# A change to a kernel

A Trainium2 kernel in raw Bass. Each change is traced through the code before it is run; then its result is given, and at the end why.

## The inputs

From the reference program:

~~~python
D_MODEL = 1024
BATCH = 1
SEQ = 256
DEPTH = 1
CHUNK = 64
Q_BLOCK = 128
HEAD_DIM = 64
D_MIX = D_MODEL
SB_HEADS = 8
SB_WIDTH = SB_HEADS * HEAD_DIM
RW_WIDTH = D_MIX - SB_WIDTH
RW_HEADS = RW_WIDTH // HEAD_DIM
DECAY_LORA = 64
AAA_LORA = 64
GATE_LORA = 128
RW_PROJ = 3 * RW_WIDTH + DECAY_LORA + AAA_LORA + GATE_LORA
PROJ_WIDTH = 3 * SB_WIDTH + RW_PROJ
D_FF = 2816
FFN_HALF = 0.5
RMS_EPS = 1e-6
LNX_EPS = 64e-5
GRID_W = 64
CTX_LEN = 256
A_HEADS = 8
A_KV_HEADS = 2
A_GROUPS = A_HEADS // A_KV_HEADS
B_HEADS = 8
B_KV_HEADS = 2
B_GROUPS = B_HEADS // B_KV_HEADS
WINDOW = 128
BLOCK = 128
ROPE_THETA = 10000.0
CONV_WIDTH = 3
LN_EPS = 1e-5
QK_EPS = 1e-6
N_MOD = 6
DEEPNORM_ALPHA = (2.0 * DEPTH) ** 0.25
DEEPNORM_BETA = (8.0 * DEPTH) ** -0.25
OFF_QA = 0
OFF_KA = OFF_QA + A_HEADS * HEAD_DIM
OFF_VA = OFF_KA + A_KV_HEADS * HEAD_DIM
OFF_QB = OFF_VA + A_KV_HEADS * HEAD_DIM
OFF_KB = OFF_QB + B_HEADS * HEAD_DIM
OFF_VB = OFF_KB + B_KV_HEADS * HEAD_DIM
def setup_inputs(seed=0):
    out = dict(first_inputs(seed))
    for name, value in second_inputs(seed + 1).items():
        if name != "x":
            out[name + "_2"] = value
    return out
def setup_inputs(seed=0):
    import zlib
    import numpy as np
    out = dict(_drawn_inputs(seed))
    spreads = {}
    factors = {'sb_q_norm': 4.313,
     'sb_k_norm': 4.529,
     'rw_w2': 6.397,
     'rw_a0': 4.218,
     'rw_k_k': 5.569,
     'rw_k_a': 3.489,
     'rw_ln_w': 4.018,
     'rw_ln_b': 8.0,
     'norm_ffn2': 3.541,
     'ctx_2': 8.0,
     'c_ctx_2': 5.106,
     'b_mod_2': 6.092,
     'b_in_2': 8.0,
     'attn_sink_2': 8.0,
     'q_norm_g_2': 8.0,
     'k_norm_g_2': 8.0,
     'w_branch_b_2': 3.617,
     'ln1_b_2': 2.872,
     'conv_b_2': 8.0,
     'ln2_b_2': 2.851}
    for name, (base, spread) in spreads.items():
        noise = np.random.default_rng([zlib.crc32(name.encode()), seed]).standard_normal(out[name].shape)
        drawn = base * np.exp(spread * noise) if base else spread * noise
        out[name] = jnp.asarray(drawn.astype(out[name].dtype))
    for name, factor in factors.items():
        out[name] = (out[name] * factor).astype(out[name].dtype)
    return out
~~~

## The kernel

This version passes the check below. Parts that the changes do not touch are left out, as marked.

~~~python
from contextlib import ExitStack
import concourse.bass as bass
from concourse import mybir
F32 = mybir.dt.float32
F32R = mybir.dt.float32r
BF16 = mybir.dt.bfloat16
ALU = mybir.AluOpType
ACT = mybir.ActivationFunctionType
ds = bass.ds
P = 128
SEQ = 256
TB = SEQ // P
D = 1024
KT = D // P
HALF = D // 2
D_FF = 2816
PAIRS = D_FF // (2 * P)
SLAB = 2048
RING = 3
N_FFN = 3 * PAIRS
N_WIN, N_MOD, N_OUT, N_CTX, N_WIN2, N_BRANCH = 13, 9, 4, 2, 14, 4
B_FFN1 = 0
B_WIN = B_FFN1 + N_FFN
B_MOD = B_WIN + N_WIN
B_OUT1 = B_MOD + N_MOD
B_CTX = B_OUT1 + N_OUT
B_FFN2 = B_CTX + N_CTX
B_WIN2 = B_FFN2 + N_FFN
B_BRANCH = B_WIN2 + N_WIN2
B_OUT2 = B_BRANCH + N_BRANCH
B_FFN3 = B_OUT2 + N_OUT
N_SLABS = B_FFN3 + N_FFN
N_SIDE = 6 * D // 256 - N_MOD
S_FFN1, S_WIN = B_FFN1, B_WIN
S_OUT1, S_CTX, S_FFN2, S_WIN2, S_BRANCH, S_OUT2, S_FFN3 = (
    b - N_MOD for b in (B_OUT1, B_CTX, B_FFN2, B_WIN2, B_BRANCH, B_OUT2, B_FFN3))
N_SPLIT = N_SLABS - N_MOD
RMS_EPS = 1e-6
LN_EPS = 1e-5
LNX_EPS = 64e-5
DECAY_SCALE = 0.6065306597126334
DEEPNORM_ALPHA = 2.0 ** 0.25
HEAD = 64
SCALE = HEAD ** -0.5
NEG = -1.0e30
LEAD = 1
ACTS, VECS, PARTS = 9, 12, 5
POOL_STEPS = 5
MOD_TILES = 2 * N_MOD
V = {}
# ... lines 51 to 57 stand in the diff
C_ALL = {"ident": (0, 128), "ones": (128, 128), "heads": (256, 64), "spread": (320, 512)}
N_ALL = 832
C_MIX = {"mask2": (0, 256), "lower": (256, 128), "same16": (384, 128), "only32": (512, 128), "only64": (640, 128),
         "suffix": (768, 128), "minus": (896, 128), "sbmask": (1024, 384), "sbneg": (1408, 384),
         "block": (1792, 128), "mean": (1920, 128), "chunk": (2048, 256)}
N_MIX = 2304
C_ATT = {"cos": (0, 256), "sin": (256, 256), "rot": (512, 128), "band": (640, 256)}
N_ATT = 896
N_ROW = 4 * D + 256 + 8
def build_block(nc, slabs, mods, x, ctx_t, vecs, c_all, c_mix, c_att, lora, rows, out):
    stack = ExitStack()
    with stack:
        def sb(name, shape, dt=F32, where=stack):
            return where.enter_context(nc.sbuf_tensor(name, shape, dt))
        def sem(name):
            return stack.enter_context(nc.semaphore(name))
        stage = sb("stage", [P, RING, SLAB])
        X = sb("x_res", [P, TB, D])
        HF = sb("h_full", [P, KT, SEQ])
        VEC = sb("vec", [P, N_VEC])
        CA = sb("c_all_sb", [P, N_ALL])
# ... lines 79 to 84 stand in the diff
        MODP = sb("mod_p", [P, 48, 2])
        ident = CA[:, 0:128]
        ones = CA[:, 128:256]
        def spread(j):
            return CA[0:16, 320 + j * 128:448 + j * 128]
        def heads(j):
            return CA[:, 256 + 16 * j:272 + 16 * j]
        w_mix = ExitStack()
        ANV = sb("anv", [P, TB, 8, 128], where=w_mix)
        BTOK = sb("b_tok", [P, TB, 512], where=w_mix)
        KTOK = sb("k_tok", [P, TB, 512], where=w_mix)
        VTOK = sb("v_tok", [P, TB, 512], where=w_mix)
        NR = sb("n_r", [P, 16, 256], where=w_mix)
        MB = sb("m_b", [P, 16, 256], where=w_mix)
        AU = sb("a_u", [P, TB, 8, 128], where=w_mix)
        RT = sb("r_t", [P, 4, SEQ], where=w_mix)
        w_mix.close()
        WHI = sb("w_hi", [P, RING, SLAB], F32R)
        WLO = sb("w_lo", [P, RING, SLAB], F32R)
        HHI = sb("h_hi", [P, KT, SEQ], F32R)
        HLO = sb("h_lo", [P, KT, SEQ], F32R)
        a_mix = ExitStack()
        U = sb("u", [P, 22, SEQ], where=a_mix)
        SBV = sb("sb_v", [P, TB, 512], where=a_mix)
        early = ExitStack()
        EA = sb("e_a", [P, 4, SEQ], where=early)
        ER = sb("e_r", [P, 4, SEQ], where=early)
        EI = sb("e_i", [P, 4, SEQ], where=early)
        AA = sb("aa", [P, 4, SEQ], where=early)
        KK = sb("kk", [P, 4, SEQ], where=early)
# ... lines 115 to 164 left out
        CX = sb("ctx_f", [P, KT, SEQ], where=ffn)
        CHI = sb("ctx_hi", [P, KT, SEQ], F32R, where=ffn)
        CLO = sb("ctx_lo", [P, KT, SEQ], F32R, where=ffn)
# ... lines 168 to 182 left out
        MF = sb("m_f", [P, KT, SEQ], where=att)
        MHI = sb("m_hi", [P, KT, SEQ], F32R, where=att)
        MLO = sb("m_lo", [P, KT, SEQ], F32R, where=att)
# ... lines 186 to 206 left out
        x_new = sem("x_new")
# ... lines 208 to 259 left out
        row_loaded = sem("row_loaded")
# ... lines 261 to 289 left out
        ln_normed = sem("ln_normed")
# ... lines 291 to 302 left out
        def vcol(name, j=0):
            return VEC[:, V[name] + j:V[name] + j + 1]
# ... lines 305 to 309 left out
        def _(sp):
            sp.dma_start(X[:, :, :], x.rearrange("t p n -> p t n")).then_inc(x_loaded, 16)
            sp.dma_start(VEC[:, :], vecs).then_inc(vec_loaded, 16)
# ... lines 313 to 326 left out
            sp.wait_ge(x_new, 20)
# ... lines 328 to 330 left out
        def _(pool):
# ... lines 332 to 335 left out
            def side(slot, i, acc):
                done = i * (RING * POOL_STEPS) + slot * POOL_STEPS
                pool.wait_ge(side_loaded[slot], i * 16 + 16)
                by = SC[:, :, 0:1].broadcast_to([P, KT, 256])
                w = MST[:, slot, :].rearrange("p (k n) -> p k n", k=KT)
                pool.tensor_tensor(w, w, by, ALU.mult).then_inc(side_step, 1)
                for n in range(1, POOL_STEPS - 1):
                    half = SLAB >> n
                    pool.wait_ge(side_step, done + n)
                    pool.tensor_tensor(MST[:, slot, 0:half], MST[:, slot, 0:half], MST[:, slot, half:2 * half], ALU.add)\
# ... lines 346 to 360 left out
            pool.wait_ge(x_new, 16)
            with pool.Fori(0, 6) as i:
                for par in range(2):
                    if par:
                        pool.wait_ge(hidden_done, LEAD + i * 2 + 2 * PAIRS)
                    else:
                        pool.wait_ge(hidden_done, LEAD + i * 2 + (2 * PAIRS - 1))
                    pool.tensor_copy(CW[:, par, :], VEC[:, ds(i * 32 + (V["conv"] + 16 * par), 16)]).then_inc(taps_ready, 1)
        @block.tensor
        def _(pe):
            def mm(out_ap, lhs, rhs, start):
                return pe.matmul(out_ap, lhs, rhs, start=start, stop=True, skip_group_check=True)
            def three(out_ap, w_hi, w_lo, h_high, h_low, first, swap=False):
                ins = None
                for n, (w, h) in enumerate(((w_hi, h_high), (w_hi, h_low), (w_lo, h_high))):
# ... lines 376 to 378 left out
            def columns(slot, c, out_ap, hi, lo):
                for k in range(KT):
# ... lines 381 to 384 left out
            def turn_x(src):
                for k in range(KT):
# ... lines 387 to 409 left out
            def ffn_products(q, turn, b):
# ... lines 411 to 414 left out
                with pe.Fori(0, PAIRS // 2) as i:
                    for par in range(1, 3):
                        p = i * 2 + par
                        pe.wait_ge(hidden_done, LEAD + i * 2 + (PAIRS * q + par - 1))
                        gate_up(b - 1, p, par % 2)
                        pe.wait_ge(hid_lo, i * 2 + (PAIRS * q + par))
                        pe.wait_ge(lo_ready, i * 6 + (b + 3 * par + 2))
                        down(slot_of(b + 1), 1 - par % 2)
                pe.wait_ge(hid_lo, PAIRS * q + PAIRS)
# ... lines 424 to 431 left out
            pe.wait_ge(hidden_done, LEAD + PAIRS)
# ... lines 433 to 496 left out
            def mod_slabs(first, n):
                for i in range(first, first + n):
                    slot = (B_MOD + i) % RING
                    pe.wait_ge(stage_ready[slot], 16 * ((B_MOD + i) // RING + 1))
                    for c in range(2):
                        for k in range(KT):
# ... lines 503 to 587 left out
            def unit_stage(n, lane, half):
                blk, g = half, lane
                b0, b1, b2 = 3 * lane, 3 * lane + 1, 3 * lane + 2
# ... lines 591 to 610 left out
                if n == 1:
# ... lines 612 to 615 left out
                    for i in range(4):
# ... lines 617 to 619 left out
                        to = PS[:, b2, o:o + 128] if i < 2 else PS[:, 6, 256 * lane + o:256 * lane + o + 128]
# ... lines 621 to 626 left out
                elif n == 3:
# ... lines 628 to 630 left out
                    ins = four(b2, lambda i: NR[:, 8 * half + 4 * lane + i, 0:128],
                               lambda i: VTOK[:, blk, hs[i] * 64:hs[i] * 64 + 64], 64)
                elif n == 4:
# ... lines 634 to 636 left out
                    ins = four(b2, lambda i: t[3][:, i, :], lambda i: t[4][:, i, :])
# ... lines 638 to 641 left out
                elif n == 6:
                    wait(act=5, vec=6)
                    ins = four(b2, lambda i: t[3][:, i, :], lambda i: t[5][:, i, :])
# ... lines 645 to 650 left out
                elif n in (8, 10):
                    wait(act=6 if n == 8 else 7, vec=8 if n == 8 else 10)
                    ins = four(b2, lambda i: t[1][:, i, :], lambda i: t[2][:, i, :])
# ... lines 654 to 656 left out
                else:
# ... lines 658 to 665 left out
                    for i in range(4):
                        h = hs[i]
                        pb, o = 64 * (h % 2), (h // 2 - 2 * g) * 64
                        ins = mm(PS[pb:pb + 64, b2, o:o + 64], AU[rs:rs + 64, blk, h, 0:64],
# ... lines 670 to 748 left out
            def values(s, bank, hi, lo):
                pe.wait_ge(lo_ready, s + 1)
                slot = slot_of(s)
                for t in range(TB):
                    for k in range(KT):
# ... lines 754 to 763 left out
            pe.wait_ge(x_new, 12)
# ... lines 765 to 833 left out
                    pe.wait_ge(o_scaled, i // 4 - 1)
                for par, copied in enumerate((pt_act, pt_vec)):
                    pe.wait_ge(copied, i + 1)
                    o = j * 128 + par * 64
                    for k in range(4):
                        ins = mm(PS[:, 6 + t, o:o + 64], PT[:, i % 2, par, k * P:(k + 1) * P],
                                 VALL[:, k, br * 128 + par * 64:br * 128 + par * 64 + 64], k == 0)
                ins.then_inc(pv_done, 1)
            for i in range(18):
                if i < 16:
                    score(i)
                if 1 <= i < 17:
                    turn_p(i - 1)
                if i >= 2:
                    weigh(i - 2)
            pe.wait_ge(o_scaled, 4)
            turn_x(OT)
            for half in range(2):
                for br in range(2):
                    s = S_BRANCH + 2 * half + br
                    pe.wait_ge(h_lo, 10)
                    pe.wait_ge(lo_ready, s + 1)
                    slot = slot_of(s)
                    for c in range(4):
                        o = (c % 2) * 256
                        for k in range(4):
                            a = k * 512 + c * P
                            ins = three(PS[:, 4 * half + 2 * br + c // 2, o:o + 256], WHI[:, slot, a:a + P],
                                        WLO[:, slot, a:a + P], HHI[:, 4 * br + k, :], HLO[:, 4 * br + k, :], k == 0)
# ... lines 863 to 869 stand in the diff
        def _(act):
            n_step = [0]
            def step(ins):
                n_step[0] += 1
                ins.then_inc(act_step, 1)
            def own():
                act.wait_ge(act_step, n_step[0])
            def high(base, p=0):
                slot = slot_of(base)
                act.wait_ge(stage_ready[slot], p * 16 + 16 * ((base + shift(base)) // RING + 1))
                if not (isinstance(p, int) and base + 3 * p < RING):
                    act.wait_ge(slabs_used, p * 3 + (base - RING + 1))
                act.activation(WHI[:, slot, :], stage[:, slot, :], ACT.Copy).then_inc(hi_ready, 1)
            def norm_sums(n, ready):
                for t in range(TB):
                    ready(t)
                    step(act.activation(XS[:, t, :], X[:, t, :], ACT.Square, accum_out=SM[:, t:t + 1]))
                own()
                act.activation(SM[:, 2:4], SM[:, 0:2], ACT.Sqrt, scale=1.0 / D, bias=EPS[:, 0:1]).then_inc(root, 1)
            def h_high(turn):
                for half in range(2):
                    act.wait_ge(h_full, 4 * turn + 2 * half + 2)
                    act.activation(HHI[:, 4 * half:4 * half + 4, :], HF[:, 4 * half:4 * half + 4, :], ACT.Copy)\
                       .then_inc(h_hi, 1)
            def ffn_act(q, b, tail):
                def pair(p, par, i, first=False, ahead=2):
                    k = i * 2 if i is not None else 0
                    six = 2 * i if i is not None else 0
                    if not first:
                        high(b + 3 * par + 2, six)
                    act.wait_ge(slabs_used, six * 3 + (b + 3 * par + (2 if first else 1)))
                    act.wait_ge(hidden_done, LEAD + k + max(PAIRS * q + par - 1, 0))
# ... lines 902 to 913 left out
                    if ahead:
                        high(b + 3 * par + 3, six)
# ... lines 916 to 918 left out
                    act.wait_ge(hidden_done, LEAD + k + (PAIRS * q + par + 1))
# ... lines 920 to 922 left out
                    if ahead:
                        high(b + 3 * par + 4, six)
                pair(0, 0, None, first=True)
                loops = PAIRS // 2 - (0 if tail else 1)
# ... lines 927 to 929 left out
                if not tail:
                    pair(None, PAIRS - 2, None)
                    pair(None, PAIRS - 1, None, ahead=0)
            act.wait_ge(vec_loaded, 32)
            act.activation(SC[:, :, :].rearrange("p k n -> p (k n)"), VEC[:, V["c"]:V["c"] + 16], ACT.Silu)\
# ... lines 935 to 938 left out
            for s in range(3):
                high(s)
            h_high(0)
            ffn_act(0, S_FFN1, True)
            norm_sums(1, lambda t: act.wait_ge(x_new, 2 * t + 2))
            act.wait_ge(mod_done, 1)
            act.activation(MODV[:, MOD_TILES:48, 0], PS[:, 7, 0:2 * N_SIDE], ACT.Copy).then_inc(mod_copied, 1)
            h_high(1)
            high(S_WIN + 2)
# ... lines 948 to 951 left out
            for s in range(11):
                copy_u(s)
                if s + 3 < 13:
                    high(S_WIN + s + 3)
# ... lines 956 to 1003 left out
            def softplus_tail(g):
# ... lines 1005 to 1009 left out
                own()
                step(act.activation(z, z, ACT.Exp, scale=-1.0))
                own()
# ... lines 1013 to 1017 left out
            def outputs(n):
# ... lines 1019 to 1022 left out
                own()
# ... lines 1024 to 1037 left out
            def copies(n, lane, half):
                b0, b1, b2 = 3 * lane, 3 * lane + 1, 3 * lane + 2
                t, blk, g = T[lane], half, lane
                todo = {3: [(t[3], b0), ("nv", b2)], 4: [(t[1], b1), (t[2], b2)], 5: [(t[3], b1)],
                        7: [(t[1], b0)], 9: [(t[1], b0)], 11: [("au", b0)], 12: [("et", b2)]}.get(n, [])
# ... lines 1043 to 1074 left out
            for s in range(3):
                high(S_OUT1 + s)
            act.wait_ge(cat_ready, 2)
            act.activation(HHI[:, :, :], HF[:, :, :], ACT.Copy).then_inc(cat_hi, 1)
            high(S_OUT1 + 3)
# ... lines 1080 to 1082 left out
            act.dma_start(ROW[:, :], rows[0:1, 0:2 * D].broadcast_to([P, 2 * D])).then_inc(row_loaded, 16)
# ... lines 1084 to 1087 left out
            high(S_CTX)
# ... lines 1089 to 1092 left out
            high(S_CTX + 1)
            norm_sums(2, lambda t: act.wait_ge(x_new, 4 + 2 * t + 2))
            high(S_FFN2)
            high(S_FFN2 + 1)
            h_high(2)
            high(S_FFN2 + 2)
            ffn_act(1, S_FFN2, True)
            high(S_WIN2 + 2)
            h_high(3)
            def out_of(turn, s, to, tile, func=ACT.Identity):
                act.wait_ge(slabs_used, S_WIN2 + s + 1)
                for a in range(2):
                    ins = act.activation(to[a], PS[:, turn % 2, a * 256:a * 256 + 256], func, bias=vcol("b2", tile + a))
# ... lines 1106 to 1115 left out
            high(S_WIN2 + 3)
            act.wait_ge(p_copied, 1)
            act.activation(TR[:, 0:2, :].rearrange("p a n -> p (a n)"), KALL[:, 1, :], ACT.Square).then_inc(k_square, 1)
            high(S_WIN2 + 4)
            win2_out(2)
            high(S_WIN2 + 5)
# ... lines 1122 to 1125 left out
            high(S_WIN2 + 6)
            win2_out(4)
            high(S_WIN2 + 7)
            win2_out(5)
            high(S_WIN2 + 8)
# ... lines 1131 to 1136 left out
            for s in range(6, 14):
                win2_out(s)
                high(S_WIN2 + s + 3)
# ... lines 1140 to 1149 left out
                if i >= 2:
                    act.wait_ge(pv_done, i - 1)
                act.activation(PT[:, i % 2, 0, :], PS[:, 4, :], ACT.Copy).then_inc(pt_act, 1)
            for i in range(17):
                if i < 16:
                    exps(i)
                if i >= 1:
                    copy_pt(i - 1)
                if i == 8:
                    act.wait_ge(sink_in, 1)
                    act.activation(SM[:, 96:112], SM[:, 96:112], ACT.Exp).then_inc(sink_exp, 1)
            h_high(4)
            for half in range(2):
                act.wait_ge(merged, half + 1)
                part = slice(4 * half, 4 * half + 4)
                act.activation(MHI[:, part, :], MF[:, part, :], ACT.Copy).then_inc(m_hi, 1)
                high(S_BRANCH + 3 + 2 * half)
                high(S_BRANCH + 4 + 2 * half)
            high(S_OUT2 + 3)
            high(S_FFN3)
            def ln_act(n):
                for t in range(TB):
                    act.wait_ge(ln_var, 2 * n + t + 1)
                    act.activation(SM[:, 16 + 4 * t + 2:16 + 4 * t + 3], SM[:, 16 + 4 * t + 1:16 + 4 * t + 2], ACT.Sqrt,
                                   bias=EPS[:, 1:2]).then_inc(ln_root, 1)
                for t in range(TB):
                    act.wait_ge(ln_scale, 2 * n + t + 1)
                    for h in range(2):
                        part = X[:, t, h * HALF:(h + 1) * HALF]
                        act.activation(part, part, ACT.Identity, scale=SM[:, 19 + 4 * t:20 + 4 * t],
# ... lines 1180 to 1189 stand in the diff
        def _(vec):
            n_step = [0]
            def step(ins):
                n_step[0] += 1
                ins.then_inc(vec_step, 1)
            def own():
                vec.wait_ge(vec_step, n_step[0])
            def low(base, p=0):
                slot = slot_of(base)
                vec.wait_ge(hi_ready, p * 3 + (base + 1))
                vec.tensor_tensor(WLO[:, slot, :], stage[:, slot, :], WHI[:, slot, :].bitcast(F32), ALU.subtract)\
                   .then_inc(lo_ready, 1)
                vec.wait_ge(lo_ready, p * 3 + (base + 1))
                vec.sem_inc(stage_free[slot], 1)
            def norm_scale(n):
                vec.wait_ge(root, n + 1)
                step(vec.reciprocal(SM[:, 4:6], SM[:, 2:4]))
                own()
                for t in range(TB):
                    vec.tensor_scalar(XS[:, t, :], X[:, t, :], SM[:, 4 + t:5 + t], None, ALU.mult)\
                       .then_inc(xs_ready, 1)
            def h_scale(turn, mul, add=None):
                for n in range(4):
                    vec.wait_ge(x_turned, 4 * turn + n + 1)
                    for k in (2 * n, 2 * n + 1):
                        ins = vec.tensor_scalar(HF[:, k, :], PS[:, 4 + n, (k % 2) * 256:(k % 2) * 256 + 256], mul(k),
                                                add(k) if add else None, ALU.mult, ALU.add if add else ALU.bypass)
                    ins.then_inc(h_full, 1)
                for half in range(2):
                    vec.wait_ge(h_hi, 2 * turn + half + 1)
                    part = slice(4 * half, 4 * half + 4)
                    vec.tensor_tensor(HLO[:, part, :], HF[:, part, :], HHI[:, part, :].bitcast(F32), ALU.subtract)\
                       .then_inc(h_lo, 1)
            def add_half(n, s, half=0.5):
                for t in range(TB):
# ... lines 1225 to 1228 left out
                    for n in range(2):
                        part = X[:, t, n * HALF:(n + 1) * HALF]
                        vec.scalar_tensor_tensor(part, PS[:, 2 * t + n, :], half, part, ALU.mult, ALU.add)\
                           .then_inc(x_new, 1)
            def ffn_vec(q, b, tail):
                def pair(par, i, first=False, ahead=2):
# ... lines 1235 to 1237 left out
                    if q == 2:
                        vec.wait_ge(center, k + (par + 1))
                        bank = 4 + 2 * (par % 2)
                        for m in range(2):
                            if m:
                                vec.wait_ge(tap_before, k + (par + 1))
                            for a in range(4):
# ... lines 1245 to 1247 left out
                                ins = vec.scalar_tensor_tensor(c, src, CW[:, par % 2, 4 * a + 2 * m:4 * a + 2 * m + 1],
                                                               c, ALU.mult, ALU.add)
# ... lines 1250 to 1252 left out
                    vec.wait_ge(silu_done, k + (PAIRS * q + par + 1))
                    vec.wait_ge(hid_hi, LEAD + k + max(PAIRS * q + par - 1, 0))
# ... lines 1255 to 1259 left out
                    vec.wait_ge(hid_hi, LEAD + k + (PAIRS * q + par + 1))
# ... lines 1261 to 1265 left out
                with vec.Fori(0, PAIRS // 2 - (0 if tail else 1)) as i:
                    for par in range(1, 3):
                        pair(par, i)
                if not tail:
                    pair(PAIRS - 2, None)
                    pair(PAIRS - 1, None, ahead=0)
# ... lines 1272 to 1279 left out
            h_scale(0, lambda k: VEC[:, V["g1"] + k:V["g1"] + k + 1])
# ... lines 1281 to 1285 left out
            h_scale(1, lambda k: vcol("g2", k))
            low(S_WIN + 2)
            step(vec.tensor_scalar(KA1[:, :], VEC[:, V["ka"]:V["ka"] + 4], -1.0, 1.0, ALU.mult, ALU.add))
            def shift_tokens(s):
                vec.wait_ge(u_copied, s + 1)
                own()
# ... lines 1292 to 1294 left out
                own()
                for a in range(2):
                    ins = vec.scalar_tensor_tensor(U[:, 2 * s + a, :], DT[:, a, :], vcol("mu", 2 * s + a),
                                                   U[:, 2 * s + a, :], ALU.mult, ALU.add)
# ... lines 1299 to 1301 left out
            for s in range(7):
                shift_tokens(s)
                low(S_WIN + s + 3)
                if s == 3:
                    vec.wait_ge(sigma_ready, 2)
                    for j in range(4):
                        step(vec.tensor_tensor_scan(ER[:, j, :], mixc("chunk"), EA[:, j, :], 0.0, ALU.mult, ALU.add))
                    own()
                    vec.tensor_tensor(flat(EA), flat(ER), flat(EA), ALU.subtract).then_inc(decay_ready, 1)
                if s == 4:
                    vec.wait_ge(sigma_ready, 3)
                    vec.wait_ge(shifted, 5)
                    for m in range(2):
                        for a in range(2):
                            j = 2 * m + a
                            step(vec.tensor_scalar(DT[:, a, :], AA[:, j, :], vcol("ka", j), KA1[:, j:j + 1],
                                                   ALU.mult, ALU.add))
                        own()
                        step(vec.tensor_tensor(U[:, 2 + 2 * m:4 + 2 * m, :], U[:, 2 + 2 * m:4 + 2 * m, :], DT[:, :, :],
                                               ALU.mult))
                        own()
            vec.wait_ge(head_root, 1)
            step(vec.tensor_scalar(RN[:, 0, :], RN[:, 0, :], 1e-12, None, ALU.max))
            own()
# ... lines 1326 to 1344 left out
            own()
# ... lines 1346 to 1356 left out
            def softplus(g):
                part = slice(2 * (g % 2), 2 * (g % 2) + 2)
                vec.wait_ge(ln_ready, g + 1)
                step(vec.scalar_tensor_tensor(LT[:, part, :], PS[:, part, 0:384], 0.0, ZT[:, part, :], ALU.max, ALU.add))
                own()
# ... lines 1362 to 1380 left out
            def shares(n, lane, half):
                b0, b1, b2 = 3 * lane, 3 * lane + 1, 3 * lane + 2
# ... lines 1383 to 1393 left out
                if n == 1:
# ... lines 1395 to 1397 left out
                    vec.tensor_tensor(t[0][:, 0:2, :], tiles(b2)[:, 0:2, :], two, ALU.mult)
                    done(vec.tensor_tensor(t[0][:, 2:4, :], tiles(6)[:, 2 * lane:2 * lane + 2, :], two, ALU.mult))
                    done(vec.tensor_tensor(NR[:, at:at + 4, :], double(b0), over(mixc("mask2"), 4), ALU.mult))
                elif n == 2:
# ... lines 1402 to 1406 left out
                    part(t[5], t[1][:, :, :], ident, ALU.add)
                elif n == 3:
                    done(vec.tensor_copy(t[4][:, :, :], tiles(b1)))
                elif n in (4, 5, 6, 8, 10):
                    to, old, bank = {4: (6, 5, b0), 5: (5, 6, b0), 6: (6, 5, b2), 8: (5, 6, b2), 10: (6, 5, b2)}[n]
                    done(vec.tensor_tensor(t[to][:, :, :], t[old][:, :, :], tiles(bank), ALU.add))
# ... lines 1413 to 1418 left out
                elif n == 12:
                    r = AR[:, 4 * g + blk:4 * g + blk + 3:2, 1, :]
                    done(vec.tensor_tensor(RT[:, 2 * g:2 * g + 2, blk * P:(blk + 1) * P],
                                           PS[:, b1, 0:256].rearrange("p (a n) -> p a n", a=2), r, ALU.add))
# ... lines 1423 to 1426 left out
            for c in range(3):
# ... lines 1428 to 1430 left out
                if c:
                    through = PS[:, 0, 0:256].rearrange("p (a n) -> p a n", a=4)
                    step(vec.tensor_tensor(ST[:, c, :, :], through, ST[:, c - 1, :, :], ALU.add))
                    own()
                    step(vec.tensor_tensor(ST[:, c, :, :], src, ST[:, c, :, :], ALU.add))
                    own()
# ... lines 1437 to 1446 left out
            own()
            for j in range(4):
                step(vec.scalar_tensor_tensor(YC[:, j, :], YS[:, j, :], vcol("lnw", j), RKR[:, j, :], ALU.mult, ALU.add))
            own()
            for j in range(4):
                ins = vec.scalar_tensor_tensor(HF[:, 4 + j, :], YC[:, j, :], vcol("lnb", j), U[:, 6 + j, :],
                                               ALU.add, ALU.mult)
# ... lines 1454 to 1461 left out
            step(vec.tensor_tensor(MODV[:, 0:MOD_TILES, :], PS[:, 7, 0:2 * MOD_TILES].rearrange("p (a n) -> p a n", n=2),
                                   over(VEC[:, V["bmod"]:V["bmod"] + MOD_TILES], 2, 2), ALU.add))
            step(vec.tensor_tensor(MODV[:, MOD_TILES:48, 0], MODV[:, MOD_TILES:48, 0],
                                   VEC[:, V["bmod"] + MOD_TILES:V["bmod"] + 48], ALU.add))
            own()
            vec.tensor_scalar(MODP[:, 0:MOD_TILES, :], MODV[:, 0:MOD_TILES, :], 1.0, None, ALU.add).then_inc(mod_ready, 1)
            vec.tensor_scalar(MODP[:, MOD_TILES:48, 0], MODV[:, MOD_TILES:48, 0], 1.0, None, ALU.add)\
# ... lines 1469 to 1471 left out
            for half in range(2):
                for k in range(4 * half, 4 * half + 4):
                    ins = vec.tensor_scalar(CX[:, k, :], CX[:, k, :], MODP[:, 8 + k, 1:2], MODV[:, k, 1:2],
                                            ALU.mult, ALU.add)
                ins.then_inc(ctx_full, 1)
            for r in range(4):
                if r >= 2:
                    vec.wait_ge(gate_rows, r - 1)
                for a in range(4):
                    col = (16 if r < 2 else 40) + 4 * (r % 2) + a
                    ins = vec.tensor_scalar(DG[:, r % 2, a, :], ident, MODV[:, col, 0:1], None, ALU.mult)
# ... lines 1483 to 1495 left out
            for n in range(2):
                vec.tensor_scalar(KALL[:, n, 256:512], PS[:, 4, n * 256:n * 256 + 256], vcol("b2", n), None, ALU.add)\
                   .then_inc(ctx_copied, 1)
            def add_value_bias(to, bank):
                return vec.tensor_tensor(to, PS[:, bank, :].rearrange("p (a n) -> p a n", a=2),
                                         over(ROWS[:, 0:256], 2), ALU.add)
# ... lines 1502 to 1504 left out
            h_scale(2, lambda k: vcol("g3", k))
# ... lines 1506 to 1509 left out
            h_scale(3, lambda k: MODP[:, 8 + k, 0:1], lambda k: MODV[:, k, 0:1])
# ... lines 1511 to 1518 left out
            vec.scalar_tensor_tensor(KALL[:, 1, :], KALL[:, 1, :], vcol("kg"), PS[:, 4, :], ALU.mult, ALU.mult)\
               .then_inc(rope_in, 1)
            low(S_WIN2 + 6)
            def rope(n, to, src, bank, tiles):
                cos, sin = over(CT[:, 0:256], tiles), over(CT[:, 256:512], tiles)
                ps = PS[:, bank:bank + (tiles + 1) // 2, :].rearrange("p b (a n) -> p (b a) n", a=2)[:, 0:tiles, :]
                vec.wait_ge(rotated, n)
                step(vec.tensor_tensor(TR[:, 0:tiles, :], ps, sin, ALU.mult))
                step(vec.tensor_tensor(to, src, cos, ALU.mult))
                own()
                return vec.tensor_tensor(to, to, TR[:, 0:tiles, :], ALU.add)
            rope(1, QN[:, 0:4, :], QR[:, 2:6, :], 5, 4).then_inc(roped, 1)
            low(S_WIN2 + 7)
            vec.wait_ge(rotated, 2)
            for n in range(2):
                src, to = (QR[:, 0, :], KALL[:, 0, 0:256]) if n == 0 else (KALL[:, 1, 0:256], KALL[:, 1, 0:256])
                step(vec.tensor_tensor(TK[:, n, :], PS[:, 3, n * 256:n * 256 + 256], CT[:, 256:512], ALU.mult))
                step(vec.tensor_tensor(to, src, CT[:, 0:256], ALU.mult))
                own()
                vec.tensor_tensor(to, to, TK[:, n, :], ALU.add).then_inc(roped, 1)
            low(S_WIN2 + 8)
            vec.wait_ge(head_root, 6)
            vec.reciprocal(RA[:, 0:256], RA[:, 0:256]).then_inc(head_rn, 1)
            low(S_WIN2 + 9)
            vec.wait_ge(head_spread, 8)
            q = flat(QR[:, 6:10, :])
            vec.scalar_tensor_tensor(q, q, vcol("qg"), PS[:, 5:7, :].rearrange("p a n -> p (a n)"), ALU.mult, ALU.mult)\
               .then_inc(rope_in, 1)
            low(S_WIN2 + 10)
            vec.wait_ge(rope_in, 2)
# ... lines 1549 to 1554 stand in the diff
                br, t, j = i // 8, (i // 4) % 2, i % 4
                vec.wait_ge(scored, i + 1)
                ps = PS[:, 2 * (i % 2):2 * (i % 2) + 2, :]
                if br == 0:
                    o = 128 * (1 - t)
                    step(vec.tensor_tensor(ps[:, :, o:o + 128], ps[:, :, o:o + 128],
                                           over(CT[:, 640 + 128 * t:768 + 128 * t], 2), ALU.add))
                    own()
                at = 2 * i
                step(vec.tensor_reduce(SM[:, at % 16:at % 16 + 2], ps, mybir.AxisListType.X, ALU.max))
                own()
                to, mx = SM[:, 32 + at:34 + at], SM[:, at % 16:at % 16 + 2]
                if br == 0:
                    vec.scalar_tensor_tensor(to, mx, -SCALE, NS[:, j:j + 5:4], ALU.mult, ALU.min).then_inc(max_done, 1)
                else:
                    vec.tensor_scalar(to, mx, -SCALE, None, ALU.mult).then_inc(max_done, 1)
            def scale_o(n):
                br, t = n // 2, n % 2
                vec.wait_ge(pv_done, 4 * n + 4)
                at = 64 + 8 * n
                if br == 0:
                    step(vec.tensor_tensor(SM[:, at:at + 8], SM[:, at:at + 8], SM[:, 96 + 8 * n:104 + 8 * n], ALU.add))
                    own()
                step(vec.reciprocal(SM[:, at:at + 8], SM[:, at:at + 8]))
                own()
                vec.tensor_tensor(OT[:, t, br * 512:br * 512 + 512].rearrange("p (h c) -> p h c", h=8),
                                  PS[:, 6 + t, :].rearrange("p (h c) -> p h c", h=8),
                                  SM[:, at:at + 8].unsqueeze(2).broadcast_to([P, 8, 64]), ALU.mult).then_inc(o_scaled, 1)
            for i in range(17):
                if i < 16:
# ... lines 1585 to 1590 left out
                if i == 7:
                    vec.wait_ge(max_done, 8)
                    for t in range(TB):
                        for par in range(2):
                            ins = vec.tensor_tensor(SM[:, 96 + 8 * t + par:104 + 8 * t + par:2],
                                                    SM[:, 32 + 8 * t + par:40 + 8 * t + par:2],
                                                    ROWS[:, 256 + 4 * par:260 + 4 * par], ALU.add)
                    ins.then_inc(sink_in, 1)
                if i == 9:
                    vec.wait_ge(sink_exp, 1)
                if i in (9, 13, 15):
                    scale_o((9, 13, 15).index(i))
            scale_o(3)
            h_scale(4, lambda k: 1.0)
            for half in range(2):
                vec.wait_ge(slabs_used, S_BRANCH + 2 * half + 2)
                part = slice(4 * half, 4 * half + 4)
                bank = 4 * half
                step(vec.tensor_tensor(flat(MF[:, part, :]), flat(GT[:, part, :]),
                                       PS[:, bank:bank + 2, :].rearrange("p a n -> p (a n)"), ALU.mult))
                step(vec.tensor_tensor(flat(MT), flat(GT[:, 8 + 4 * half:12 + 4 * half, :]),
                                       PS[:, bank + 2:bank + 4, :].rearrange("p a n -> p (a n)"), ALU.mult))
                own()
                vec.tensor_tensor(flat(MF[:, part, :]), flat(MF[:, part, :]), flat(MT), ALU.add).then_inc(merged, 1)
                vec.wait_ge(m_hi, half + 1)
                vec.tensor_tensor(MLO[:, part, :], MF[:, part, :], MHI[:, part, :].bitcast(F32), ALU.subtract)\
                   .then_inc(m_lo, 1)
                low(S_BRANCH + 3 + 2 * half)
                low(S_BRANCH + 4 + 2 * half)
            low(S_OUT2 + 3)
# ... lines 1621 to 1627 stand in the diff
                    step(vec.tensor_tensor(YT[:, t, :], GB[:, n, :], y, ALU.mult))
                    own()
                    step(vec.scalar_tensor_tensor(X[:, t, :], X[:, t, :], DEEPNORM_ALPHA, YT[:, t, :], ALU.mult, ALU.add))
                    own()
                    for h in range(2):
                        step(vec.bn_stats(BN[:, t, h, :], X[:, t, h * HALF:(h + 1) * HALF]))
                    own()
                    vec.bn_aggr(SM[:, 16 + 4 * t:18 + 4 * t], BN[:, t, :, :].rearrange("p a n -> p (a n)"))\
                       .then_inc(ln_var, 1)
                def factors(t):
                    vec.wait_ge(ln_root, 2 * n + t + 1)
                    step(vec.reciprocal(SM[:, 19 + 4 * t:20 + 4 * t], SM[:, 18 + 4 * t:19 + 4 * t]))
                    own()
                    vec.scalar_tensor_tensor(SM[:, 24 + t:25 + t], SM[:, 16 + 4 * t:17 + 4 * t], -1.0,
                                             SM[:, 19 + 4 * t:20 + 4 * t], ALU.mult, ALU.mult).then_inc(ln_scale, 1)
                residual(0)
                vec.wait_ge(slabs_used, used)
# ... lines 1645 to 1650 stand in the diff
                        vec.wait_ge(ln_normed, 4 * n + 2 * t + h + 1)
                        step(vec.tensor_tensor(X[:, t, part], X[:, t, part], ROW[:, h * HALF:(h + 1) * HALF], ALU.mult))
                        own()
                        vec.tensor_tensor(X[:, t, part], X[:, t, part], ROW[:, D + h * HALF:D + (h + 1) * HALF], ALU.add)\
# ... lines 1655 to 1664 stand in the diff
    return np.ascontiguousarray(np.concatenate([np.asarray(p, np.float32).reshape(P, -1) for p in pieces], axis=1))
def constants():
    import numpy as np
    i, j = np.arange(P)[:, None], np.arange(P)[None, :]
    heads = np.zeros((P, 4, 16))
    spread = np.zeros((P, 4, P))
    for t in range(4):
        for h in range(2):
            heads[64 * h:64 * h + 64, t, 2 * t + h] = 1
            spread[2 * t + h, t, 64 * h:64 * h + 64] = 1
    c_all = place([np.eye(P), np.ones((P, P)), heads, spread], N_ALL)
    same = lambda n: i // n == j // n
    on = np.ones((P, P))
    strict = i < j
    c_mix = place([
        strict & same(64), (i <= j) & same(64),
        (j < i) & same(64),
        same(16), same(32) & ~same(16), same(64) & ~same(32),
        -1.0 * (i >= j), -on,
        strict, on, strict,
        np.where(strict, 0, NEG), 0 * on, np.where(strict, 0, NEG),
        same(64), same(64) / 64.0,
        np.where(np.arange(SEQ)[None, :] % 64 == 0, 0.0, 1.0) * np.ones((P, 1)),
    ], N_MIX)
    grid, theta, n_freq = 64, np.float32(10000.0), HEAD // 4
    freq = theta ** (-np.arange(n_freq, dtype=np.float32) / np.float32(n_freq))
    pos = np.arange(SEQ)
    where = np.arange(P) % HEAD
    axis = np.where((where < 32)[:, None], (pos // grid)[None, :], (pos % grid)[None, :]).astype(np.float32)
    angle = axis * freq[where % 16][:, None].astype(np.float32)
# ... lines 1695 to 1704 left out
def layout(i):
# ... lines 1706 to 1713 left out
    def ffn(gate, up, down):
        g, u, d = by_columns(gate), by_columns(up), by_rows(down)
        order = [g[0], u[0]]
        for p in range(1, PAIRS):
            order += [g[p], u[p], d[p - 1]]
        return order + [d[PAIRS - 1]]
    w = f["w_in"][0]
    sb, rw = w[:, :1536], w[:, 1536:]
    win = np.concatenate([rw[:, 1536:1664], rw[:, 1664:1792], rw[:, 512:1024], rw[:, 0:512], rw[:, 1024:1536],
                          sb[:, 0:1024]], axis=1)
    w2 = f["w_in_2"][0]
    by_head = np.concatenate([np.arange(h * HEAD, (h + 1) * HEAD) for h in HEAD_ORDER])
    qa, ka, va = w2[:, 0:512][:, by_head], w2[:, 512:640], w2[:, 640:768]
    qb, kb, vb = w2[:, 768:1280][:, by_head], w2[:, 1280:1408], w2[:, 1408:1536]
    keys, values = np.concatenate([ka, kb], axis=1), np.concatenate([va, vb], axis=1)
    ba, bb = by_columns(f["w_branch_a_2"][0][by_head], 512), by_columns(f["w_branch_b_2"][0][by_head], 512)
    mod = by_columns(f["w_mod_2"][0])
    slabs = (ffn(f["ffn1_gate"][0], f["ffn1_up"][0], f["ffn1_down"][0])
             + list(by_columns(win)) + list(by_rows(sb[:, 1024:1536]))
             + list(mod[:N_MOD]) + list(by_rows(f["w_out"][0]))
             + list(by_columns(keys)) + list(by_columns(values))
             + ffn(f["ffn2_gate"][0], f["ffn2_up"][0], f["ffn2_down"][0])
             + list(by_columns(keys)) + list(by_columns(values))
             + list(by_columns(np.concatenate([qa, qb, w2[:, 1536:]], axis=1)))
             + [ba[0], bb[0], ba[1], bb[1]] + list(by_rows(f["w_out_2"][0]))
             + ffn(f["w_up_2"][0][:, :D_FF], f["w_up_2"][0][:, D_FF:], f["w_down_2"][0]))
    slabs = np.stack(slabs)
    def cols(v):
        return v.reshape(-1, P).T
    mu = f["rw_mu"][0]
    mu = np.concatenate([mu[1536:1664], mu[1664:1792], mu[512:1024], mu[0:512], mu[1024:1536]])
    b2 = f["b_in_2"][0]
    b2 = np.concatenate([b2[512:640], b2[1280:1408], b2[0:512][by_head], b2[768:1280][by_head], b2[1536:]])
    twice = lambda v: np.concatenate([v, v]).reshape(P, 1)
    cw, cb = f["conv_w_2"][0], f["conv_b_2"][0]
    taps = np.concatenate([cw, cb[None]], axis=0).reshape(4, 2, PAIRS, 2, P)
    taps = taps.transpose(4, 2, 1, 3, 0).reshape(P, PAIRS * 16)
    taps = np.concatenate([taps, np.zeros((P, 16), np.float32)], axis=1)
    c2 = np.stack([cols(f["c_2"][0]), cols(f["c_ctx_2"])], axis=2).reshape(P, 16)
    vecs = np.concatenate([
        cols(f["norm_ffn1"][0]), cols(f["norm_mix"][0]), cols(f["norm_ffn2"][0]), twice(f["sb_q_norm"][0]),
# ... lines 1755 to 1761 stand in the diff
    rows = np.concatenate([f["ln1_g_2"][0], f["ln1_b_2"][0], f["ln2_g_2"][0], f["ln2_b_2"][0],
                           b_in[640:768], b_in[1408:1536], f["attn_sink_2"][0]]).reshape(1, N_ROW)
    return {
        "slabs": slabs, "mods": np.ascontiguousarray(mod[N_MOD:]), "x": f["x"][0].reshape(TB, P, D),
        "ctx_t": f["ctx_2"][0].T.reshape(KT, P, SEQ).transpose(1, 0, 2),
        "vecs": vecs, "c_all": c_all, "c_mix": c_mix, "c_att": c_att, "lora": lora, "rows": rows,
    }
def kernel(**inputs):
    import numpy as np
    import concourse.bacc as bacc
    from concourse.bass_utils import run_bass_kernel_spmd
    nc = bacc.Bacc("TRN2", target_bir_lowering=False, num_devices=1)
    arrays = {f"in_{k}": np.ascontiguousarray(v) for k, v in layout(inputs).items()}
    args = [nc.dram_tensor(k, a.shape, mybir.dt.from_np(a.dtype), kind="ExternalInput").ap()
            for k, a in arrays.items()]
    out = nc.dram_tensor("out", (TB, P, D), F32, kind="ExternalOutput").ap()
    build_block(nc, *args, out)
    r = run_bass_kernel_spmd(nc, [arrays], core_ids=[0])
    return r.results[0]["out"].reshape(1, SEQ, D)
~~~

## The check

Each version is built for the chip and then run in the instruction-level simulator with its race detector on. The run must end, and the outputs must be finite and agree with the reference within bounds. A version can fail by a data race, a semaphore race, a deadlock, NaN or inf, wrong values, a read of memory that it has not written, or a refusal by the build. The simulator fills memory that was never written with NaN and refuses most reads of bytes that still belong to an earlier tile. The race detector takes semaphore waits and drains, with what follows from them, as order. Queue order serves between TensorE's matmuls and transposes, except in the row-tile case below; on another engine it does not order a compute instruction's write after an earlier compute instruction's read, whatever the distance. It also counts as data races, when nothing orders them, two engines on one PSUM bank and 32-partition quadrant, reads included; two matmuls from different row tiles of one tiling mode into one bank and quadrant; and two Pool instructions in which different Q7 cores both read or both write the same 16 partitions, the cores being counted from each operand's start partition. A wait on an engine's compute instruction covers its earlier compute instructions. Most reads of SBUF or PSUM bytes last written under another tensor's name are refused, padding included.

## Change 1, to the kernel above

~~~diff
--- before.py
+++ after.py
@@ -51,7 +51,7 @@
 _at = 0
 for _name, _n in (("g1", KT), ("g2", KT), ("g3", KT), ("sbq", 1), ("sbk", 1), ("sbo", 4), ("mu", 14),
                   ("w0", 4), ("a0", 4), ("kk", 4), ("ka", 4), ("rk", 4), ("lnw", 4), ("lnb", 4),
-                  ("c", 2 * KT), ("bmod", 48), ("b2", 26), ("qg", 1), ("kg", 1), ("conv", 16 * (PAIRS + 1))):
+                  ("c", 2 * KT), ("bmod", 48), ("b2", 26), ("qg", 1), ("kg", 1), ("ln1g", KT), ("ln1b", KT), ("conv", 16 * (PAIRS + 1))):
     V[_name] = _at
     _at += _n
 N_VEC = _at
@@ -79,6 +79,7 @@
         ZERO = sb("zero", [P, 512], BF16)
         MODV = sb("mod_v", [P, 48, 2])
         SC = sb("silu_c", [P, KT, 2])
+        GAIN = sb("gain", [P, 2, KT])
         BN = sb("bn", [P, TB, 2, 6])
         SM = sb("small", [P, 128])
         EPS = sb("eps", [P, 4])
@@ -863,7 +864,7 @@
                     ins.then_inc(slabs_used, 1)
             pe.wait_ge(m_lo, 2)
             out_products(S_OUT2, MHI, MLO)
-            pe.wait_ge(x_new, 16)
+            pe.wait_ge(ln_normed, 4)
             turn_x(X)
             ffn_products(2, 5, S_FFN3)
         @block.scalar
@@ -1180,10 +1181,10 @@
                                        bias=SM[:, 24 + t:25 + t]).then_inc(ln_normed, 1)
             high(S_FFN3 + 1)
             ln_act(0)
+            h_high(5)
+            high(S_FFN3 + 2)
             act.wait_ge(x_new, 16)
             act.dma_start(ROW[:, :], rows[0:1, 2 * D:4 * D].broadcast_to([P, 2 * D])).then_inc(row_loaded, 16)
-            h_high(5)
-            high(S_FFN3 + 2)
             ffn_act(2, S_FFN3, False)
             ln_act(1)
         @block.vector
@@ -1549,6 +1550,11 @@
             rope(3, QN[:, 4:8, :], QR[:, 6:10, :], 3, 4).then_inc(roped, 1)
             for s in range(11, 17):
                 low(S_WIN2 + s)
+            step(vec.tensor_tensor(GAIN[:, 0, :], VEC[:, V["ln1g"]:V["ln1g"] + KT], MODP[:, 32:40, 0], ALU.mult))
+            step(vec.tensor_tensor(GAIN[:, 1, :], VEC[:, V["ln1b"]:V["ln1b"] + KT], MODP[:, 32:40, 0], ALU.mult))
+            own()
+            step(vec.tensor_tensor(GAIN[:, 1, :], GAIN[:, 1, :], MODV[:, 24:32, 0], ALU.add))
+            own()
             step(vec.tensor_scalar(NS[:, :], ROWS[:, 256:264], -1.0, None, ALU.mult))
             own()
             def maxima(i):
@@ -1621,7 +1627,6 @@
             low(S_FFN3)
             def layer_norm(n, used):
                 vec.wait_ge(block_done, 4 + n)
-                vec.wait_ge(row_loaded, 16 * n + 16)
                 vec.wait_ge(gate_row_copied, 4)
                 def residual(t):
                     y = PS[:, 2 * t:2 * t + 2, :].rearrange("p a n -> p (a n)")
@@ -1645,6 +1650,8 @@
                 residual(1)
                 factors(0)
                 factors(1)
+            def layer_gain(n):
+                vec.wait_ge(row_loaded, 16 * n + 16)
                 for t in range(TB):
                     for h in range(2):
                         part = slice(h * HALF, (h + 1) * HALF)
@@ -1655,10 +1662,12 @@
                            .then_inc(x_new, 1)
             low(S_FFN3 + 1)
             layer_norm(0, S_OUT2 + N_OUT)
-            h_scale(5, lambda k: MODP[:, 32 + k, 0:1], lambda k: MODV[:, 24 + k, 0:1])
+            h_scale(5, lambda k: GAIN[:, 0, k:k + 1], lambda k: GAIN[:, 1, k:k + 1])
+            layer_gain(0)
             low(S_FFN3 + 2)
             ffn_vec(2, S_FFN3, False)
             layer_norm(1, S_FFN3 + N_FFN)
+            layer_gain(1)
     return nc
 def place(pieces, width):
     import numpy as np
@@ -1755,7 +1764,7 @@
         twice(f["sb_k_norm"][0]), cols(f["sb_out_norm"][0]), cols(mu), cols(f["rw_w0"][0]), cols(f["rw_a0"][0]),
         cols(f["rw_k_k"][0]), cols(f["rw_k_a"][0]), cols(f["rw_r_k"][0].reshape(-1)), cols(f["rw_ln_w"][0]),
         cols(f["rw_ln_b"][0]), c2, cols(f["b_mod_2"][0]), cols(b2), twice(f["q_norm_g_2"][0]),
-        twice(f["k_norm_g_2"][0]), taps], axis=1)
+        twice(f["k_norm_g_2"][0]), cols(f["ln1_g_2"][0]), cols(f["ln1_b_2"][0]), taps], axis=1)
     c_all, c_mix, c_att = constants()
     lora = np.stack([np.concatenate([f["rw_w2"][0], f["rw_a2"][0]]), f["rw_g2"][0]], axis=1)
     b_in = f["b_in_2"][0]
~~~

### Trace

1. The hunks, in order.
 - `V` gains `ln1g` and `ln1b` (8 columns each) before `conv`, so `N_VEC` grows by 16.
 - A new SBUF tensor `GAIN` [P, 2, 8] appears after `SC`.
 - The PE wait before `turn_x(X)` goes from `x_new` 16 to `ln_normed` 4.
 - On ACT, `h_high(5)` and `high(S_FFN3 + 2)` move ahead of the `x_new` 16 wait and the second `ROW` DMA.
 - On vector, four-term `GAIN` arithmetic is added before `NS`, from `VEC`, `MODP` and `MODV`.
 - `layer_norm` loses the `row_loaded` wait, and its tail becomes `layer_gain(n)`, which takes that wait.
 - `h_scale(5)` uses `GAIN` and runs before `layer_gain(0)`; `layer_gain(1)` ends the kernel.
 - `layout` inserts two pieces before `taps`.

2. Column layout. The names run `qg, kg, ln1g, ln1b, conv`; the pieces run q_norm, k_norm, `cols(ln1_g)`, `cols(ln1_b)`, `taps`. `cols` of 1024 values gives [128, 8], which is KT columns, and column k holds features 128k to 128k+127, the tile held by `HF[:, k, :]`. The pool tap copy starts at `i * 32 + V["conv"] + 16 * par`; at i=5, par=1 it covers conv+176 to conv+191, inside the 16*12 columns. `V["conv"]` moved together with the data, so this closes.

3. Space. `VEC` and `GAIN` grow by 64 bytes each per partition. The left-out allocations prevent a total, and the growth is small.

4. Is `GAIN` computed from finished data? `VEC` was loaded under `vec_loaded`, and `h_scale(0)` on this engine already used it. `MODV[:, 24:32, 0]` lies in `MOD_TILES:48` (18 to 47): ACT copied it and vector added the bias with `step(...)` and `own()`. `MODP[:, 32:40, 0]` comes from the later `tensor_scalar(MODP[:, MOD_TILES:48, 0], ...)`. The Trainium skill warns that DVE queue order does not protect a same-engine read after write, so a wait is needed. After that write, `rope` issues `step(...)` instructions and then `own()`, and a wait on a later vector instruction covers the earlier ones. That `own()` closes it.

5. Inside the new block, both products are stepped and followed by `own()`; the in-place add on `GAIN[:, 1, :]` follows, and a second `own()` comes after it. All operands are [P, 8] fp32 in SBUF starting at partition 0, with stride 2 for the `MODP` and `MODV` slices, which `tensor_tensor` allows. All inputs share one start quadrant, so the mismatched-quadrant hang does not apply. `n_step` increases by three in step with `vec_step`. The printed uses of `vec_step` are only through `own()`; users elsewhere are not shown.

6. Is the algebra right? The old value is (z*g + b)*MODP[32+k] + MODV[24+k], with z the normalized X. The new one is z*(g*MODP) + (b*MODP + MODV). `h_scale` applies `mul(k)` by `ALU.mult` and `add(k)` by `ALU.add`. The [P, 1] slices are fp32 in SBUF, legal as scalar operands. The two agree up to rounding.

7. Does PE read a finished X? `ln_act(0)` issues four activations over (t, h), each incrementing `ln_normed`; the first round totals 4. PE waiting for 4 sees every quarter of X written. The next increments, 5 to 8, come only from `ln_act(1)`, which waits for `ln_var` 3, which depends on FFN3 products issued by PE after this wait. No other increment can meet the wait.

8. What did `x_new` 16 also cover for PE? Residual reads of banks 0-3 come before `ln_var`. `ln_root` feeds `factors`, which increments `ln_scale`, and `ln_act` waits for `ln_scale` before normalizing. So `ln_normed` 4 implies that both `residual(0)` and `residual(1)` finished. Banks 4-7, the target of `turn_x`, were last read in the merge, and `pe.wait_ge(m_lo, 2)` comes after both merges. The first FFN3 products into either group are therefore behind those readers.

9. Can `layer_gain(0)` overwrite X while PE is still transposing it? This is the most exposed access, since it rewrites X in place. Before it, vector executes `h_scale(5)`, waiting for `x_turned` 21, 22, 23 and 24. Bank 4+n carries tiles 2n and 2n+1, so 24 stands for k=7; the increment lines are left out, but the consumer reads all eight tiles under these counts. A wait on PE's last transpose covers its earlier ones, both token tiles included. For n=3 the wait `vec.wait_ge(x_turned, 4 * turn + n + 1)` closes the write-after-read.

10. Inside `layer_gain(0)`, the waits `ln_normed` 1, 2, 3 and 4 are retained, so X from ACT is ordered before the multiply. `own()` separates the multiply from the add, and the add increments `x_new` to 13 through 16. `ROW` is guarded by `row_loaded` 16 ahead of its first read. Nothing in the printed `residual` or `factors` reads `ROW`, so the move leaves no uncovered consumer there.

11. `ROW` reload. ACT waits for `x_new` 16 before issuing the DMA. The increment on the last add covers all eight `ROW` reads of `layer_gain(0)`. The reload raises `row_loaded` to 32, and `layer_gain(1)` waits for 16*1+16 = 32. The DMA moved later on its queue but is still before `ffn_act(2, ...)`, so it is issued long before its use.

12. Circular waits. ACT: `ln_act(0)`, `h_high(5)` needing `h_full` 22 and 24, `high(S_FFN3 + 2)`, then `x_new` 16. Vector: `h_scale(5)` needs `x_turned` and `h_hi` 11 and 12, both supplied without `x_new` 16; next `layer_gain(0)` gives 16, then `low(S_FFN3 + 2)`. `high(S_FFN3 + 2)` needs `slabs_used` at S_FFN3, met when the output products end, and a stage slot freed by `low(S_FFN3 - 1)`, which is earlier on vector. With the old order of ACT, `h_high(5)` would have stood behind `x_new` 16 and vector would have blocked; the reorder removes exactly that cycle.

13. `HF`, `HHI` and `HLO` reuse. `h_scale(5)` overwrites `HF` after `h_hi` 10 and its own `HLO` subtraction for turn 4; the latter is covered because PE waited for `h_lo` 10 before reaching these transposes. ACT overwrites `HHI` after `h_full` 22, which follows transposes queued behind the branch products on PE. `HLO` follows `h_hi`. The order holds.

14. Other `x_new` users. Pool still waits for 16 before the taps, and those taps are needed only in FFN3, after `layer_gain(0)` can finish. PE may start gate and up products while vector is in `layer_gain(0)`; those use `HHI`, `HLO` and the weights, whereas the gain step touches only X and `ROW` in SBUF. ACT's `ffn_act` starts after `x_new` 16 as before, so SBUF reuse by it is no earlier.

15. Final layer. `layer_norm(1)` reads the gained X, since `layer_gain(0)` completed under waits: ACT's FFN3 work follows `x_new` 16, and vector waits on it. `layer_gain(1)` brings `x_new` to 20, which is what SP awaits for output. X thus receives gain and bias exactly once per layer.

16. Weighing: no fault is met in the printed lines. The riskiest access is the in-place gain on X against the PE transposes, closed by the `x_turned` 24 wait in `h_scale(5)`. Remaining doubt sits in left-out lines: the `turn_x` increments, possible fixed `vec_step` counts, and the unseen space total. The forecast is a pass.

Verdict before the run: it passes the check (chance of passing: 91 in 100).

### Result

The version passed the check.

## Why change 1 passed

A near version deadlocked:

~~~text
DeadlockException: Deadlock detected!
simulate(): machine quiescent with 16 timeline(s) still parked — deadlock:
  core 0 I-258: parked on SemWait { wait: SyncWait { sync_type: semaphore, id: 120, ant_name: Some("x_new"), wait_mode: sem_ge_imm, wait_value: Some(16), wait_reg: None }, receive_overhead_ns: 8 }
  core 0 I-4394: parked on SemWait { wait: SyncWait { sync_type: semaphore, id: 127, ant_name: Some("h_lo_ready"), wait_mode: sem_ge_imm, wait_value: Some(12), wait_reg: None }, receive_overhead_ns: 12 }
[cut]
~~~

From that version to this one:

~~~diff
--- before.py
+++ after.py
@@ -1182,8 +1182,8 @@
             high(S_FFN3 + 1)
             ln_act(0)
+            h_high(5)
+            high(S_FFN3 + 2)
             act.wait_ge(x_new, 16)
             act.dma_start(ROW[:, :], rows[0:1, 2 * D:4 * D].broadcast_to([P, 2 * D])).then_inc(row_loaded, 16)
-            h_high(5)
-            high(S_FFN3 + 2)
             ffn_act(2, S_FFN3, False)
             ln_act(1)
@@ -1628,5 +1628,4 @@
             def layer_norm(n, used):
                 vec.wait_ge(block_done, 4 + n)
-                vec.wait_ge(row_loaded, 16 * n + 16)
                 vec.wait_ge(gate_row_copied, 4)
                 def residual(t):
@@ -1653,4 +1652,5 @@
                 factors(1)
             def layer_gain(n):
+                vec.wait_ge(row_loaded, 16 * n + 16)
                 for t in range(TB):
                     for h in range(2):
~~~

The likeliest break is a circular wait around `x_new` 16. This version runs `h_scale(5, ...)` before `layer_gain(0)`, and only `layer_gain(0)` raises `x_new` from 12 to 16. `h_scale(5)` itself waits for `h_hi` 11 and 12, which come from ACT's `h_high(5)`. The pass therefore rests on `h_high(5)` standing before `act.wait_ge(x_new, 16)`.

The near version had that wait first. ACT then stopped at `x_new` 16 and vector stopped at `h_hi` 11. PE stopped at `h_lo` 12, because vector never wrote the turn-5 `HLO`. The message prints waits on `x_new` 16 and on `h_lo_ready` 12. The first is ACT's or Pool's, as both wait for 16, and the second is likely PE's. The `h_hi` wait is not among the printed lines. The rule comes from the code: a wait must not precede, on its own queue, an instruction needed by the producer of its count.

The other risk is the in-place gain on `X` while PE transposes it. `vec.wait_ge(x_turned, 4 * turn + n + 1)` reaches 24 before `layer_gain(0)` writes, while `ln_normed` 4 orders PE after ACT's normalization. `ROW` stays protected: its reload still follows `x_new` 16. Moving the `row_loaded` wait has no part in the cycle, since the first load was issued long before.

On a chip. No chip run of this version is shown, and a pass in the simulator leaves that open.

The trace in hindsight. Step 12 decided it: it named the cycle of the old ACT order, which the near version's run shows. Step 9 closed the in-place write on `X`. Step 1 is false in "four-term `GAIN` arithmetic": the hunk adds three `tensor_tensor` instructions, as step 5 counts. Step 8 is false in "therefore": the last readers of banks 4-7 before FFN3 are `h_scale(5)`'s reads of `PS[:, 4 + n, ...]`, not the merge. They precede `h_hi` and the `HLO` subtraction on vector, so `h_lo` 12 covers them if PE waits for it before FFN3; that line is left out, and the message shows such a wait. The pass settles, for the simulator, the doubts on space, on the `turn_x` increments and on fixed `vec_step` counts, which rested on left-out lines.

To carry over. When work that raises a semaphore is moved behind a handshake with another engine, check that the other engine's half of the handshake is queued before its own wait on that semaphore. Recheck the write-after-read on any buffer then updated in place.
